# A change to a kernel

A Trainium2 kernel in raw Bass. Each change is traced through the code before it is run; then its result is given, and at the end why.

## The inputs

From the reference program:

~~~python
D_MODEL = 1024
BATCH = 1
SEQ = 512
DEPTH = 2
GRID_W = 64
CTX_LEN = 256
HEAD_DIM = 64
ROPE_THETA = 10000.0
EPS = 1e-6
Q_BLOCK = 128
A_Q_HEADS = 8
A_KV_HEADS = 2
A_WIDTH = A_Q_HEADS * HEAD_DIM
A_KV_WIDTH = A_KV_HEADS * HEAD_DIM
B_WIDTH = D_MODEL // 2
B_WINDOWS = (2, 4, 8, 16)
B_GROUPS = len(B_WINDOWS)
B_GROUP_W = B_WIDTH // B_GROUPS
EVEN_IN = A_WIDTH + 2 * A_KV_WIDTH + B_WIDTH
EVEN_MIX = A_WIDTH + B_WIDTH
C_Q_HEADS = 16
C_KV_HEADS = 4
C_WIDTH = C_Q_HEADS * HEAD_DIM
C_KV_WIDTH = C_KV_HEADS * HEAD_DIM
ODD_IN = C_WIDTH + 2 * C_KV_WIDTH
WINDOW = 128
N_SIDE = WINDOW // Q_BLOCK
BAND_BLOCKS = 2 * N_SIDE + 1
BAND_LEN = BAND_BLOCKS * Q_BLOCK
FFN_HIDDEN = int(math.ceil(8 * D_MODEL / 3 / 256)) * 256
N_EVEN = (DEPTH + 1) // 2
N_ODD = DEPTH // 2
NORM_EPS = 1e-6
A_HEADS = 8
A_NOPE = 64
A_ROPE = 32
A_KV_RANK = 128
A_V_DIM = 64
A_SCALE = (A_NOPE + A_ROPE) ** -0.5
IDX_HEADS = 8
IDX_DIM = 64
TOPK_MAX = 256
B_HEADS = 4
B_QK_DIM = 64
C_HEADS = 16
def setup_inputs(seed=0):
    out = dict(first_inputs(seed))
    for name, value in second_inputs(seed + 1).items():
        if name != "x":
            out[name + "_2"] = value
    return out
def setup_inputs(seed=0):
    import zlib
    import numpy as np
    out = dict(_drawn_inputs(seed))
    spreads = {}
    factors = {'g_pre_mix': 2.685,
     'we_q_gain': 8.0,
     'we_k_gain': 8.0,
     'wo_sink': 64.0,
     'norm_mix_2': 6.447,
     'norm_ffn_2': 6.014,
     'norm_final_2': 8.096,
     'ev_kv_gain_2': 8.0,
     'ev_lambda_2': 7.579,
     'ev_subln_2': 8.0,
     'od_cmp_pe_2': 4.639}
    for name, (base, spread) in spreads.items():
        noise = np.random.default_rng([zlib.crc32(name.encode()), seed]).standard_normal(out[name].shape)
        drawn = base * np.exp(spread * noise) if base else spread * noise
        out[name] = __import__('jax').numpy.asarray(drawn.astype(out[name].dtype))
    for name, factor in factors.items():
        out[name] = (out[name] * factor).astype(out[name].dtype)
    return out
~~~

## The kernel

This version passes the check below. Parts that the changes do not touch are left out, as marked.

~~~python
import math
from contextlib import ExitStack, contextmanager
import numpy as np
import concourse.bass as bass
from concourse import mybir
F32 = mybir.dt.float32
F32R = mybir.dt.float32r
BF16 = mybir.dt.bfloat16
ALU = mybir.AluOpType
ACT = mybir.ActivationFunctionType
AX = mybir.AxisListType
P = 128
D = 1024
DC = D // P
SEQ = 512
# ... lines 16 to 26 left out
CMP_N = 31
CMP_LEN = 32
CMP_STRIDE = 16
# ... lines 30 to 40 left out
    def __init__(self, eng, sem):
        self.eng, self.sem, self.n, self.i, self.per, self.base = eng, sem, 0, None, 0, 0
# ... lines 43 to 63 left out
    def __init__(self, nc, ctx):
        self.nc, self.ctx, self.total = nc, ctx, {}
        self.sems = {}
        self.counted = []
        self.slab_count = 0
        self.side_in = 0
        self.base0 = -(-nc.sbuf_base // 64) * 64
        self.stages = []
        self.row_uses = {}
# ... lines 73 to 77 left out
    def reserve(self, name, n):
        self.sem(name)
        if name not in self.counted:
            self.counted.append(name)
            self.total[name] = 1
        base = self.total[name]
        self.total[name] = base + n
        return base
# ... lines 86 to 95 left out
    def __init__(self, kit):
        self.kit = kit
        self.prev = self.next = None
        kit.stages.append(self)
# ... lines 100 to 110 left out
    def __init__(self, kit):
        super().__init__(kit)
        kit.reserve("w_lo_ready", 2)
        kit.reserve("slab_mm", 2)
        kit.reserve("psum_free0", 1)
        kit.reserve("psum_free1", 1)
        kit.reserve("o_free", 2)
# ... lines 118 to 123 left out
    def __init__(self, kit, cols, shift, groups, hi, lo, twice=False):
        self.kit, self.cols, self.shift, self.groups, self.hi, self.lo, self.twice = kit, cols, shift, groups, hi, lo, twice
        self.T = groups[-1][1]
        self.shift_at = (SEQ, TOK + 2) if twice else (self.T,)
        self.b = {n: kit.reserve(n, c) for n, c in (("pre_hi", DC), ("pre_lo", DC), ("mean_ready", 1), ("r_ready", 1))}
# ... lines 129 to 158 left out
        k, T = self.kit, self.T
# ... lines 160 to 163 left out
    def __init__(self, kit, w, cols_in, x_in, consts_in, rest_in, masks):
        super().__init__(kit)
        self.w, self.cols_in, self.x_in, self.consts_in, self.rest_in, self.masks = w, cols_in, x_in, consts_in, rest_in, masks
        for name in ("cols_in", "x_in", "consts_in", "rest_in", "silu_0", "silu_c", "mod_mm", "mod_row", "mod_turn", "mod_done", "x_sq", "x_acc"):
            kit.sem(name)
        for c in range(DC):
            kit.sem(f"mod_in{c}")
        self.pre = Pre(kit, kit.scale_mix[:, 0], kit.shift_mix[:, 0], X_CTX, kit.h_hi, kit.h_lo)
# ... lines 172 to 246 left out
        tiles = lambda t: t[:, 0:self.TILES, :].rearrange("p (j b) m -> p j b m", b=4)
# ... lines 248 to 268 left out
class ModRows:
    def __init__(self, kit, w, first, count, per, groups, parts, gated=False):
        self.kit, self.w, self.first, self.per, self.groups, self.parts = kit, w, first, per, groups, parts
        self.turns, self.ops = count // per, per * len(groups)
        self.double = not gated
        self.b_done = kit.reserve("mrow_done", self.turns)
        self.b_op = kit.reserve("mrow_op", self.turns * self.ops)
        self.uses = {}
        for s in range(2 if self.double else 1):
            for q in range(per):
                self.uses[s, q] = kit.row_uses.get((s, q), 0)
                kit.row_uses[s, q] = self.uses[s, q] + (self.turns // 2 if self.double else self.turns)
                kit.sem(f"mrow_in{s}{q}")
# ... lines 282 to 301 left out
    def finish(self, dve, chain):
        k = self.kit
        at = slice(self.first, self.first + self.turns * self.per)
# ... lines 305 to 319 left out
def means(pe, k, bank, squares, T, start=True, stop=True):
    for g, (t0, t1) in enumerate(((0, SEQ), (SEQ, T))[:1 + (T > SEQ)]):
        ins = pe.matmul(k.ps[:, bank + g, 0:t1 - t0], k.ones[:], squares[:, t0:t1], start=start, stop=stop, skip_group_check=True)
# ... lines 323 to 327 left out
    def __init__(self, kit, groups, cols, norm_cols, shift, hi, lo, twice=False):
        super().__init__(kit)
        self.groups, self.cols, self.T = groups, cols, groups[-1][1]
        kit.stages[-2].feed(self)
        self.b = {n: kit.reserve(n, c) for n, c in (("y_mean", 1), ("y_rstd", 1), ("gate_t", DC), ("gate_x", DC), ("sq_ready", DC), ("sq_used", DC - 1))}
        self.pre = Pre(kit, norm_cols, shift, groups, hi, lo, twice)
# ... lines 334 to 338 left out
        k, T, b = self.kit, self.T, self.b
# ... lines 340 to 354 left out
        k, T, b = self.kit, self.T, self.b
# ... lines 356 to 369 left out
    def __init__(self, kit, src, cols, dst):
        super().__init__(kit)
        self.src, self.cols, self.dst, self.T = src, cols, dst, SEQ
        kit.stages[-2].feed(self)
        self.b = {n: kit.reserve(n, 1) for n in ("y_mean", "y_rstd")}
# ... lines 375 to 379 left out
        k, b, T = self.kit, self.b, self.T
# ... lines 381 to 384 left out
class Linear(Stage):
    def __init__(self, kit, w, hi, lo, groups, mode, dst=None, segs=None, rows=None, norm=None, post=None, tiles=None, close=False, latent=()):
        super().__init__(kit)
        self.rows, self.norm, self.post = rows, norm, post
        self.step = 1 if close else 2
        self.few_rows = rows is not None and mode != "gated" and rows.turns < w.shape[0]
        self.order, self.beside, self.latent, self.to = tiles, None, latent, None
        self.feeds = False
        self.w, self.hi, self.lo, self.mode, self.dst = w, hi, lo, mode, dst
        self.tokens = groups
        self.M, self.KT, self.T = w.shape[0], w.shape[2] // P, groups[-1][1]
        self.shifted = norm is not None and norm.shift is not None
        self.halves = self.shifted and self.T == SEQ
        self.groups = [(0, SEQ // 2), (SEQ // 2, SEQ + 2)] if self.halves else ([(0, SEQ), (SEQ + 2, TOK + 4)] if norm.twice else [(0, SEQ), (SEQ, TOK + 2)]) if self.shifted else groups
        self.segs = segs or [(0, self.M, 1.0)]
        M = self.M
        self.n0 = kit.slab_count
        kit.slab_count += M
        self.b_hi = kit.reserve("w_hi_ready", M)
        self.b_lo = kit.reserve("w_lo_ready", M)
        self.b_mm = kit.reserve("slab_mm", M)
        for e in range(2):
            kit.reserve(f"psum_free{e}", (M + 1) // 2 if self.slot(0) == e else M // 2)
            kit.sem(f"raw_in{e}")
        self.b_silu = kit.reserve("silu_ready", M // 2 if mode == "gated" else 0)
        self.b_act = kit.reserve("act_ready", M // 2 if mode == "gated" else 0)
        self.b_su = kit.reserve("silu_used", M // 2 if mode == "gated" else 0)
        self.b_gate = kit.reserve("gate_in", M // 2 if mode == "gated" else 0)
        self.b_ev = kit.reserve("evicted", 2 * M if self.shifted and mode == "copy" else 0)
        if post:
            self.feed()
# ... lines 416 to 427 left out
    def feed(self, to=None):
        self.feeds, self.to = True, to
        self.b_out, self.b_sq, self.b_sum = (self.kit.reserve(n, self.M - int(n == "sq_used" and to is not None)) for n in ("tile_out", "sq_ready", "sq_used"))
    def square(self, act, m, e):
        k, T = self.kit, self.T
        act.activation(k.f_sq[:, e % 2, :T].unsqueeze(1), self.tile(m), ACT.Square, scale=D ** -0.5).then_inc(k.sems["sq_ready"], 1)
    def tile(self, m):
        m = self.order[m] if self.order else m
        return self.dst[:, bass.ds(m, 1) if not isinstance(m, int) else slice(m, m + 1), :self.T]
# ... lines 437 to 473 left out
    def empty(self, eng, scale, m, e, last=False):
        k, s, T = self.kit, self.slot(e), self.T
        eng.wait_ge(k.sems["slab_mm"], m + (self.b_mm + 1))
        dst, src = self.tile(m), self.main(s).unsqueeze(1)
        tokens = self.tokens
        if self.norm:
            r = k.n_r[:, :T].unsqueeze(1)
# ... lines 481 to 570 left out
        pairs, T = self.M // 2, self.T
# ... lines 572 to 596 left out
        ins = pool.tensor_tensor(k.w_lo[:, s, 0:self.KT * P], k.w_raw[:, s, 0:self.KT * P], k.w_hi[:, s, 0:self.KT * P].bitcast(F32), ALU.subtract)
# ... lines 598 to 647 left out
    def products(self, pe):
        k = self.kit
        def tile(m, i, e, parts=None, wait=lambda part, c: None):
# ... lines 651 to 654 left out
            for g, (t0, t1) in enumerate(self.columns(m) if self.latent else self.groups):
                low = g > 0
                for n, (part, c) in enumerate(parts):
# ... lines 658 to 661 left out
                    if g == 0:
                        wait(part, c)
# ... lines 664 to 672 left out
        if isinstance(a, Split):
            def wait(part, c):
# ... lines 675 to 679 left out
            tile(0, 0, 0, [(part, c) for part in (0, 2, 1) for c in order], wait)
# ... lines 681 to 715 left out
    def vector(self, dve, chain):
        k, T = self.kit, self.T
        if self.norm:
            dve.wait_ge(k.sems["r_ready"], self.norm.b["r_ready"] + 1)
        if self.mode == "gated":
# ... lines 721 to 723 left out
            with chain.loop(self.M // 2, 4 + (2 if self.shifted else 0)) as p:
# ... lines 725 to 744 left out
                at = bass.ds(p, 1) if not isinstance(p, int) else slice(p, p + 1)
                chain.mark(dve.tensor_copy(k.act_hi[:, at, :T], k.f_t[:, :T].unsqueeze(1)))
                dve.wait_ge(chain.sem, chain.value())
                dve.tensor_tensor(k.act_lo[:, at, :T], k.f_t[:, :T].unsqueeze(1), k.act_hi[:, at, :T].bitcast(F32), ALU.subtract).then_inc(k.sems["act_ready"], 1)
# ... lines 749 to 777 left out
class Rope(Stage):
    def __init__(self, kit, t, m0, m1, rot, table, hi=None, lo=None, lo0=0, T=SEQ):
        super().__init__(kit)
        self.t, self.m0, self.n, self.rot, self.table = t, m0, m1 - m0, rot, table
        self.hi, self.lo, self.lo0, self.T = hi, lo, lo0, T
        self.b_mm = kit.reserve("rot_mm", self.n)
        self.b_c = kit.reserve("rot_cos", self.n)
        self.b_a = kit.reserve("rot_sum", self.n)
        self.b_h = kit.reserve("rot_hi", self.n if lo is not None else 0)
        self.b_d = kit.reserve("rot_done", self.n if lo is not None else 0)
# ... lines 788 to 795 left out
    def at(self, m, first=None):
        first = self.m0 if first is None else first
        return bass.ds(m + first, 1) if not isinstance(m, int) else slice(first + m, first + m + 1)
# ... lines 799 to 807 left out
    def gpsimd(self, pool, chain):
        k = self.kit
        def body(m, e):
            self.before(pool, "rot_sum", self.b_a, m, 2)
            pool.tensor_tensor(k.rot_c[:, e % 2, :].unsqueeze(1), self.t[:, self.at(m), 0:SEQ], self.table[:, 0, :].unsqueeze(1), ALU.mult).then_inc(k.sems["rot_cos"], 1)
        self.turns(pool, body)
    def scalar(self, act, chain):
        k, T = self.kit, self.T
        if self.lo is None:
            return
        def body(m, e):
            if T > SEQ:
                self.before(act, "rot_done", self.b_d, m, 2)
                chain.link(act.activation(k.rot_q[:, e % 2, SEQ:T].unsqueeze(1), self.t[:, self.at(m), SEQ:T], ACT.Copy))
            act.wait_ge(k.sems["rot_sum"], m + (self.b_a + 1))
            act.activation(self.hi[:, self.at(m), 0:T], k.rot_q[:, e % 2, 0:T].unsqueeze(1), ACT.Copy).then_inc(k.sems["rot_hi"], 1)
        self.turns(act, body, chain if T > SEQ else None, 1)
    def vector(self, dve, chain):
        k, T = self.kit, self.T
        def low(m, e):
            dve.wait_ge(k.sems["rot_hi"], m + (self.b_h + 1))
            dve.tensor_tensor(self.lo[:, self.at(m, self.lo0), 0:T], k.rot_q[:, e % 2, 0:T].unsqueeze(1), self.hi[:, self.at(m), 0:T].bitcast(F32),
                              ALU.subtract).then_inc(k.sems["rot_done"], 1)
        def body(m, e):
# ... lines 832 to 835 left out
            if self.lo is None:
                dve.tensor_tensor(self.t[:, self.at(m), 0:SEQ], k.rot_s[:].unsqueeze(1), k.rot_c[:, e % 2, :].unsqueeze(1), ALU.add).then_inc(k.sems["rot_sum"], 1)
# ... lines 838 to 859 left out
    def __init__(self, kit, linear, rot, table, rot_c, tiles):
        self.kit, self.linear, self.rot, self.table, self.rot_c = kit, linear, rot, table, rot_c
        self.tiles = tiles
        linear.attach(self)
        self.b = {name: kit.reserve(name, len(tiles)) for name in ("rot_mm", "rot_cos", "rot_sum", "rot_done")}
        self.b["rot_hi"] = kit.reserve("rot_hi", sum("lo" in tile for tile in tiles))
# ... lines 866 to 897 left out
        S = self.kit.sems
# ... lines 899 to 931 left out
    def __init__(self, kit, linear, rot, table, rot_c, tiles, first_v, v_tok, keys):
        super().__init__(kit, linear, rot, table, rot_c, tiles)
        self.first_v, self.v_tok, self.keys = first_v, v_tok, keys
        self.b_keys = kit.reserve("keys_moved", 2)
        self.b_turned, self.b_tok = kit.reserve("v_turned", 4), kit.reserve("v_tok_in", 4)
# ... lines 937 to 980 left out
class CompressBeside(RopeBeside):
    BANKS = (4, 5)
    GATES, MAIN, SMALL = slice(0, 192), slice(192, 320), slice(320, 384)
    SCORES, TURNED, OUT, PAIRS, FIRST = 2, 3, 6, 8, 11
    def __init__(self, kit, linear, rot, table, rot_c, tiles, w1, w1_in, first_v, toks, q0):
        super().__init__(kit, linear, rot, table, rot_c, tiles)
        self.q0 = q0
        self.q_tile = [self.at(9 + n) for n in range(self.PAIRS)]
# ... lines 989 to 995 stand in the diff
    def pair(self, n):
        return n if 0 <= n < self.PAIRS else None
    def head(self, n):
        return 8 * (n // 4) + n % 4
    def cmp_out(self, pe, n):
# ... lines 1001 to 1004 left out
        for a in range(2):
            rows = slice(32 * a, 32 * a + 32)
# ... lines 1007 to 1016 left out
    def cmp_scores(self, pe, n):
        k = self.kit
        pe.wait_ge(*self.count("rot_hi", self.split_no(self.q_tile[n])))
        pe.wait_ge(*self.count2("comp_out", 1))
        if n >= 1:
            pe.wait_ge(*self.count2("cs_sub", n))
        for qi in range(QT):
            out = k.ps[:, self.SCORES, qi * 64:qi * 64 + 64]
            pe.matmul(out, k.qkv2[:, self.q0 + n, qi * P:(qi + 1) * P], k.k_cmp[:, n // 4, :], start=True, stop=False, skip_group_check=True)
            ins = pe.matmul(out, k.ident_b, k.cmp_mask[:, qi, :], start=False, stop=True, skip_group_check=True)
        ins.then_inc(k.sems["cs_mm"], 1)
    def cmp_soft(self, dve, chain, n):
        k, S = self.kit, self.kit.sems
        bc = lambda ap: ap.unsqueeze(2).to_broadcast([P, 8, 32])
# ... lines 1031 to 1046 left out
    def bank7(self, cols):
        return self.kit.ps[:, 7, cols]
    def tensor(self, pe, m):
        super().tensor(pe, m)
        k, S = self.kit, self.kit.sems
        if m == 7:
            pe.wait_ge(*self.count2("gate_sig", 1))
            for t in range(QT):
                ins = pe.transpose(self.bank7(slice(48 * t, 48 * t + 48)), self.linear.tile(4)[0:48, 0, t * P:(t + 1) * P], k.ident[0:48, 0:48])
            ins.then_inc(S["gate_turned"], 1)
        if m in (8, 9):
            kind = m - 8
            if kind == 0:
                pe.wait_ge(S["side_in"], self.w1_in)
                pe.wait_ge(S["doubled"], self.b_dbl + 16 * 8)
                pe.wait_ge(*self.count2("gates_in", 1))
            else:
# ... lines 1064 to 1074 stand in the diff
        if m == 11:
            self.values_out(pe)
        for step, lag in ((self.cmp_out, 2), (self.cmp_turn, 1), (self.cmp_scores, 0)):
            n = self.pair(m - self.FIRST - lag)
# ... lines 1079 to 1081 left out
        if v >= 0:
            self.is_out(pe, m - 1)
            if v == 0:
                pe.wait_ge(*self.count2("comp_out", 2))
            else:
                pe.wait_ge(*self.count2("v_tok_in", v))
            for t in range(QT):
                ins = pe.transpose(self.bank7(slice(t * P, (t + 1) * P)), self.linear.tile(m - 1)[:, 0, t * P:(t + 1) * P], k.ident[:])
# ... lines 1090 to 1096 stand in the diff
        ins.then_inc(k.sems["comp_out_mm"], 1)
    def values_out(self, pe):
        k = self.kit
        pe.wait_ge(*self.count2("comp_gel", 2))
        pe.wait_ge(*self.count2("comp_out", 1))
        for g in range(4):
            ins = pe.matmul(k.ps[32 * (g % 2):32 * (g % 2) + 32, 7, (g // 2) * HD:(g // 2 + 1) * HD], k.gel[:, g, :], k.w2[:, 1, :], start=True, stop=True, skip_group_check=True)
        ins.then_inc(k.sems["comp_out_mm"], 1)
    def scalar(self, act, chain, m):
        super().scalar(act, chain, m)
        k, S = self.kit, self.kit.sems
        if m == 6:
            act.wait_ge(*self.count("rot_sum", 2))
            self.is_out(act, 3)
            for kind in range(2):
                for e in range(2):
                    rows = slice(64 * e, 64 * e + 64)
                    src = k.qkv2[rows, 8 + 2 * kind:10 + 2 * kind, :]
                    act.dma_start(k.kc2[kind][0:64, e:4:2, :], src).then_inc(S["doubled"], 16)
                    act.dma_start(k.kc2[kind][64:128, e:4:2, 0:SEQ - 1], src[:, :, 1:SEQ]).then_inc(S["doubled"], 16)
        if m == 7:
            self.is_out(act, 4)
            gates = self.linear.tile(4)[0:48, 0, :]
# ... lines 1120 to 1126 stand in the diff
                           bias=k.pe_term[:, kind:kind + 1]).then_inc(S["comp_gel"], 1)
        n = self.pair(m - self.FIRST - 2)
        if n is not None:
            act.wait_ge(*self.count2("cs_sub", n + 1))
            act.activation(k.c_s[:, n % 2], k.c_s[:, n % 2], ACT.Exp).then_inc(S["cs_exp"], 1)
    def vector(self, dve, chain, m):
        super().vector(dve, chain, m)
        k, S = self.kit, self.kit.sems
        if m == 0:
            dve.memset(k.gel[:, :, CMP_N:32], 0.0)
            chain.link(dve.memset(k.k_cmp[:], 0.0))
        if m == 7:
# ... lines 1139 to 1148 stand in the diff
                rows = slice(64 * a, 64 * a + 64)
                ins = dve.tensor_scalar(k.k_cmp[rows, :, 32 * a:32 * a + 32], k.ps[rows, 7, self.SMALL].rearrange("p (g n) -> p g n", n=32), HD ** -0.5, None, ALU.mult)
            ins.then_inc(S["comp_out"], 1)
        if m == 11:
            dve.wait_ge(*self.count2("comp_out_mm", 2))
            dve.tensor_copy(k.v_cmp[:], k.ps[0:64, 7, 0:128]).then_inc(S["comp_out"], 1)
# ... lines 1155 to 1165 left out
        if 0 <= v < 4:
            dve.wait_ge(*self.count2("v_turned", v + 1))
            dve.tensor_copy(self.toks[v // 2][:, :, (v % 2) * P:(v % 2 + 1) * P], self.bank7(slice(0, SEQ)).rearrange("p (t c) -> p t c", c=P)).then_inc(S["v_tok_in"], 1)
class ModBeside:
    def __init__(self, kit, linear, w, turns, loads, others=(), last=False):
        self.kit, self.linear, self.w, self.turns, self.loads, self.others, self.last = kit, linear, w, turns, loads, others, last
        self.made = set()
        linear.attach(self)
        for name in ("wide_in0", "wide_in1", "wide_used", "wide_row", "wide_turn"):
            kit.sem(name)
    def tensor(self, pe, m):
        k, S, n = self.kit, self.kit.sems, self.turns.get(m)
        if n is not None and n not in self.made:
            self.made.add(n)
            pe.wait_ge(S[f"wide_in{n % 2}"], 16 * (n // 2 + 1))
            for j in range(4):
                ins = pe.matmul(k.ps[32 * j:32 * j + 32, 7, :], k.silu_c[:, n, :], k.wide_ring[:, n % 2, j * 512:(j + 1) * 512],
                                start=(n == 0), stop=(n == DC - 1), skip_group_check=True)
# ... lines 1184 to 1189 left out
    def scalar(self, act, chain, m):
        k, S = self.kit, self.kit.sems
# ... lines 1192 to 1195 left out
        if m == 2:
            for dst, src in self.others:
                act.dma_start(dst, src).then_inc(S["side_in"], 16)
# ... lines 1199 to 1208 left out
        tiles = lambda t: t[:, first:first + 16, :].rearrange("p (j b) m -> p j b m", b=4)
# ... lines 1210 to 1213 left out
class FrontBeside:
    N, VALUES, HALVES = 5, 5, ((0, 0), (1, 1), (0, 1))
    def __init__(self, kit, first, linear, wide, rot, table, hi, lo, v_tok, keys, loads):
        self.kit, self.linear, self.wide, self.rot, self.table, self.hi, self.lo, self.v_tok = kit, linear, wide, rot, table, hi, lo, v_tok
        self.first, self.keys, self.loads = first, keys, loads
        kit.sem("side_in")
        kit.side_in += 16 * len(loads)
        linear.beside = self
        self.b = {name: kit.reserve(name, n) for name, n in (
            ("head_sq", 5), ("head_sum", 5), ("head_std", 5), ("head_rstd", 5), ("head_spread", 5), ("head_n", 5), ("rot_mm", 5), ("rot_cos", 5), ("rot_sum", 5), ("rot_hi", 5), ("rot_done", 5),
            ("v_turned", 1), ("keys_moved", 2))}
# ... lines 1225 to 1232 left out
    def cols(self, n):
        return slice(12 * (n % 2), 12 * (n % 2) + 12)
# ... lines 1235 to 1239 left out
        k, S = self.kit, self.kit.sems
# ... lines 1241 to 1271 left out
    def scalar(self, act, chain, m):
        k, S = self.kit, self.kit.sems
# ... lines 1274 to 1276 left out
        if m == self.linear.M + 1:
            for dst, src in self.loads:
                act.dma_start(dst, src).then_inc(S["side_in"], 16)
# ... lines 1280 to 1314 left out
        k, S = self.kit, self.kit.sems
# ... lines 1316 to 1351 left out
class LatentBeside(RopeBeside):
    BANKS = (6, 7)
    PAIRS, ROUNDS, LATENT, NOPE, VALUES = 4 * QT, TOPK // 8, 6, 8, 22
    def __init__(self, kit, linear, rot, table, rot_c, tiles, loaded, w_uk):
        super().__init__(kit, linear, rot, table, rot_c, tiles)
        self.loaded, self.w_uk = loaded, w_uk
        self.b_uk = kit.dma_count("uk_in", 1)
        self.b2 = {name: kit.reserve(name, n) for name, n in (
            ("iw_turned", 1), ("iw_in", 1), ("idx_mm", self.PAIRS), ("idx_relu", self.PAIRS), ("idx_acc", self.PAIRS),
            ("ckv_sq", 1), ("ckv_mean", 1), ("ckv_r", 1), ("ckv_n", 1), ("ckv_turned", 1), ("ckv_tok", 1),
            ("lat_mm", 4), ("lat_in", 4), ("vb_turned", 4), ("vb_in", 4), ("lam_dots", 1), ("lam_exp", 1))}
    def count2(self, name, n):
        return self.kit.sems[name], self.b2[name] + n
# ... lines 1365 to 1368 left out
    def tensor(self, pe, m):
        super().tensor(pe, m)
        k, S = self.kit, self.kit.sems
# ... lines 1372 to 1376 left out
        if 4 <= m < 8:
            j = m - 4
            pe.wait_ge(*self.count("rot_sum", j + 2))
            for qi in range(QT):
# ... lines 1381 to 1386 left out
                for a in range(2):
                    rows = slice(64 * a, 64 * a + 64)
# ... lines 1389 to 1400 left out
        if 0 <= i < 4:
# ... lines 1402 to 1406 left out
            for a in range(2):
                rows = slice(64 * a, 64 * a + 64)
# ... lines 1409 to 1420 left out
    def scalar(self, act, chain, m):
        super().scalar(act, chain, m)
        k, S = self.kit, self.kit.sems
# ... lines 1424 to 1445 left out
        if 0 <= v < 4:
            act.wait_ge(*self.count2("vb_turned", v + 1))
            act.activation(k.qkv2[:, 22 + v, :], k.ps[:, 5, :], ACT.Copy).then_inc(S["vb_in"], 1)
    def gpsimd(self, pool, m):
        if m == 2:
            pool.wait_ge(self.kit.sems["side_in"], self.loaded)
        super().gpsimd(pool, m)
    def vector(self, dve, chain, m):
        k, S = self.kit, self.kit.sems
        if m == 0:
            dve.wait_ge(S["side_in"], self.loaded)
# ... lines 1457 to 1467 left out
        if m == 8:
            dve.wait_ge(*self.count2("idx_acc", self.PAIRS))
            for qi in range(1, QT):
                d = slice(qi * P, (qi + 1) * P)
# ... lines 1472 to 1488 left out
        if m == 12:
# ... lines 1490 to 1492 left out
            dve.tensor_scalar(k.subln[:, 1:2], k.subln[:, 0:1], 1.0 - LAM_INIT, None, ALU.mult)
# ... lines 1494 to 1513 left out
    def __init__(self, kit, batches):
        super().__init__(kit)
        self.batches = batches
        self.b_t = kit.reserve("tp_ready", len(batches))
        self.b_f = kit.reserve("tp_free", len(batches))
        self.b_h = kit.reserve("tp_hi", sum(1 for b in batches if b[3]))
# ... lines 1520 to 1546 left out
    def __init__(self, kit, J, batches, scores, tiles, slots, pv, prepare, marks, finish, pt, spread=False, sink=None, unroll=False, queries=None, meanwhile=None):
        super().__init__(kit)
        self.pt, self.unroll, self.meanwhile = pt, unroll or J <= 2, meanwhile
        self.wide = max(len(tiles(unit[1])) for batch in batches for unit in batch) * P > 512
        self.slots_qk, self.by_qk, self.by_max = (2, 2, 2) if self.wide else (4, 3, 2)
        self.queries = queries
        self.b_q = kit.reserve("q_staged", 4 * J * len(batches) if queries else 0)
        self.J, self.batches, self.scores = J, batches, scores
        self.tiles, self.slots, self.pv, self.prepare, self.marks, self.finish = tiles, slots, pv, prepare, marks, finish
        self.spread, self.sink = spread, sink
        self.units = [(a, qi, n, i, tr) for n, batch in enumerate(batches) for a, qi, i, tr in batch]
        self.U, self.B, self.Z = len(self.units), len(batches), len(batches[0])
        assert self.U % 2 == 0 and self.B % 2 == 0
        self.ca = [int(tr) for *_, tr in self.units]
        self.cb = [int(tr and len(tiles(qi)) > 1) for _, qi, _, _, tr in self.units]
        n = J * self.U
        self.b = {s: kit.reserve(s, c) for s, c in (
            ("scores_ready", n), ("neg_max", n), ("probs_ready", n), ("prepared", n), ("tr_a", J * sum(self.ca)), ("tr_b", J * sum(self.cb)),
            ("pt_a", J * sum(self.ca)), ("pt_b", J * sum(self.cb)), ("pv_ready", J * self.B), ("o_free", J * self.B),
            ("spread_ready", J * self.B * int(spread)))}
# ... lines 1567 to 1633 left out
        k, S = self.kit, self.kit.sems
# ... lines 1635 to 1676 left out
        k, S = self.kit, self.kit.sems
# ... lines 1678 to 1724 left out
        k, S = self.kit, self.kit.sems
# ... lines 1726 to 1757 left out
    def __init__(self, kit, J, scores, pv, prepare, finish, pt, one=False, spread=False, adds=None):
        super().__init__(kit)
        self.spread = spread
        self.J, self.N, self.B, self.scores, self.pv, self.prepare, self.finish, self.pt, self.one, self.adds = J, J * QT, J * 2, scores, pv, prepare, finish, pt, one, adds
        self.b = {s: kit.reserve(s, c) for s, c in (
            ("scores_ready", self.N), ("neg_max", self.N), ("probs_ready", self.N), ("prepared", self.N),
            ("tr_a", 0 if one else self.N), ("pt_a", 0 if one else self.N), ("tr_b", self.N), ("pt_b", self.N),
            ("pv_ready", self.B), ("spread_ready", self.B if spread else 0), ("o_free", self.B),
            ("part_ready", self.B if adds else 0), ("part_used", self.B if adds else 0))}
# ... lines 1767 to 1783 left out
        k, S = self.kit, self.kit.sems
# ... lines 1785 to 1820 left out
        k, S = self.kit, self.kit.sems
# ... lines 1822 to 1849 left out
        k, S = self.kit, self.kit.sems
# ... lines 1851 to 1878 left out
class Load(Stage):
    def __init__(self, kit, loads, wait=True):
        super().__init__(kit)
        self.wait = wait
        self.loads = loads
        self.b = kit.side_in
        kit.side_in += 16 * len(loads)
        kit.sem("side_in")
    def scalar(self, act, chain):
        for dst, src in self.loads:
            act.dma_start(dst, src).then_inc(self.kit.sems["side_in"], 16)
        if self.wait:
            act.wait_ge(self.kit.sems["side_in"], self.b + 16 * len(self.loads))
class Scale(Stage):
    def __init__(self, kit, steps):
        super().__init__(kit)
        self.steps = steps
# ... lines 1896 to 1904 stand in the diff
    def col(self, i, q):
        at = (i * (self.T // P) + q) * self.g
        return slice(at, at + self.g)
    def scalar(self, act, chain):
        k, S, T = self.kit, self.kit.sems, self.T
# ... lines 1910 to 1916 left out
    def tensor(self, pe):
        k, S, T = self.kit, self.kit.sems, self.T
        for i in range(len(self.tiles)):
            pe.wait_ge(S["hn_sq"], self.b["hn_sq"] + i + 1)
# ... lines 1921 to 1926 stand in the diff
                pe.wait_ge(S["hn_done"], self.b["hn_done"] + i - 1)
            spread_columns(pe, k, self.spread(i), k.hn_rcol[:, self.col(i, 0).start:self.col(i + 1, 0).start], self.g, T).then_inc(S["hn_spread"], 1)
    def spread(self, i):
        return flat(self.kit.ps[:, 2 + 2 * (i % 2):4 + 2 * (i % 2)])
    def vector(self, dve, chain):
        k, S, T = self.kit, self.kit.sems, self.T
        n = self.col(len(self.tiles), 0).start
        dve.wait_ge(S["hn_std"], self.b["hn_std"] + 1)
        dve.reciprocal(k.hn_rcol[:, 0:n], k.hn_col[:, 0:n]).then_inc(S["hn_rstd"], 1)
# ... lines 1936 to 1941 stand in the diff
        self.jobs = jobs
        self.b_m = kit.reserve("job_mm", len(jobs))
        self.b_f = kit.reserve("job_free", len(jobs))
        self.b_h = kit.reserve("job_hi", sum(1 for j in jobs if j[2]))
    def tensor(self, pe):
        k, S = self.kit, self.kit.sems
# ... lines 1948 to 1954 left out
        k, S = self.kit, self.kit.sems
# ... lines 1956 to 1960 left out
        k, S, h = self.kit, self.kit.sems, 0
# ... lines 1962 to 1967 left out
def window_means(k, u, loads):
    def part(pool, chain, g, n):
        if g == 0 and n == 0:
            pool.wait_ge(k.sems["side_in"], loads)
# ... lines 1972 to 1989 left out
    def __init__(self, kit, tiles, in_place=False, chunks=()):
        super().__init__(kit)
        self.chunks = list(chunks)
        self.tiles, self.in_place = tiles, in_place
        self.b = kit.reserve("split_hi", len(tiles))
        self.b_lo = kit.reserve("split_lo", len(tiles))
    def scalar(self, act, chain):
        k, S = self.kit, self.kit.sems
# ... lines 1998 to 2010 left out
        k, S = self.kit, self.kit.sems
# ... lines 2012 to 2015 left out
    def __init__(self, kit, out, src):
        super().__init__(kit)
        self.out, self.src = out, src
        kit.sem("stored")
# ... lines 2020 to 2023 left out
    def __init__(self, kit, act_part):
        super().__init__(kit)
        self.act_part = act_part
    def scalar(self, act, chain):
        self.act_part(act, chain)
def memory(kit):
# ... lines 2030 to 2054 left out
    k.qkv2, k.qkv2_hi = at("qkv2", [P, 26, SEQ], F32, A), at("qkv2_hi", [P, 26, SEQ], F32R, A)
# ... lines 2056 to 2086 left out
    k.w_uv = at("w_uv", [P, 8, HD], F32, A + 53248)
# ... lines 2088 to 2094 left out
    k.kc2 = [at(f"kc2{n}", [P, 4, SEQ], F32, o) for n, o in enumerate((H + 32768, H + 40960))]
# ... lines 2096 to 2123 left out
    k.kv_gain, k.subln = small("kv_gain", [P, 1]), small("subln", [P, 2])
# ... lines 2125 to 2135 left out
    k.w1k, k.w1v = (at(n, [P, CMP_LEN // 2, P], F32, c[0] + o) for n, o in (("w1k", 0), ("w1v", 8192)))
# ... lines 2137 to 2148 left out
    k.pe = small("pe", [P, 2, CMP_LEN // 2])
    k.pe_term = small("pe_term", [P, 2])
# ... lines 2151 to 2158 left out
    T, (h_hi, h_lo) = cols, h
# ... lines 2160 to 2168 left out
def plan(k, d):
    ds = lambda j, at=0, n=1: slice(at + j, at + j + n) if isinstance(j, int) else bass.ds(j + at, n)
    dsx = lambda j, mul, at, n: slice(j * mul + at, j * mul + at + n) if isinstance(j, int) else bass.ds(j * mul + at, n)
# ... lines 2172 to 2174 left out
    rest = [
# ... lines 2176 to 2179 left out
        (k.kv_gain[:], d["kv_gain"]), (k.subln[:, 0:1], d["subln"]), (k.lam[:], d["lam"]), (k.pe[:], d["pe"]), (k.w2[:], d["w2"])]
# ... lines 2181 to 2193 left out
    def queries(hi, lo, tile, lo_tile, col0=0, width=256):
        def of(j, n):
            c = slice(col0 + width * n, col0 + width * n + width)
            return hi[:, ds(j, tile), c], lo[:, ds(j, lo_tile), c]
        return of
    def stacked_scores(pe, s, a, q0, keys, regions, masks=()):
        for c, t0, width in regions:
            for part in range(2):
                ins = pe.matmul(s[:, c:c + width], k.qs[:, a, q0:q0 + P], keys[:, part, t0:t0 + width], start=(part == 0), stop=(part == 1 and not masks), skip_group_check=True)
        for c, mask in masks:
            ins = pe.matmul(s[:, c:c + P], k.ident_b, mask, start=False, stop=True, skip_group_check=True)
        return ins
    def pair_pv(v, terms, pt, units):
        def pv(pe, o, j, n):
            made = [lambda i=i, a=a: pe.matmul(o[64 * a:64 * a + 64, 256 + i * P:256 + (i + 1) * P],
                                               k.rinv[:, units(n, a, i):units(n, a, i) + 1].to_broadcast([P, HD]), k.ident[:],
                                               start=True, stop=True, skip_group_check=True)
                    for i in range(2) for a in range(2)]
            return made + [lambda i=i, a=a, slot=slot, t=t, c0=c0, c1=c1: pe.matmul(
                o[64 * a:64 * a + 64, c0:c1], v(a, t), pt[:, n % 2, a, slot, c0:c1], start=(i == 0), stop=True, skip_group_check=True)
                for i, (slot, t, c0, c1) in enumerate(terms(n)) for a in range(2)]
        return pv
    def times_spread(dst):
        def finish(dve, chain, o, j, n):
            return dve.tensor_tensor(dst(j, n), o[:, 0:256].unsqueeze(1), k.spread[:].unsqueeze(1), ALU.mult)
# ... lines 2219 to 2237 left out
    Attend(k, 4, [four(0), four(1)],
# ... lines 2239 to 2242 left out
           queries=queries(k.qkv_hi, k.lo_0, 0, 0), meanwhile=window_means(k, k.u_tiles, k.side_in))
# ... lines 2244 to 2276 left out
        tiles, regions, masks = window_tiles(qi), [], []
# ... lines 2278 to 2287 left out
    def sinks(j, a):
        at = slice(8 * (j // 4) + 4 * a + j % 4, 8 * (j // 4) + 4 * a + j % 4 + 1)
# ... lines 2290 to 2295 left out
    Load(k, [(k.table[:, 0], d["table64"]), (k.table[:, 1], d["table32"])], wait=False)
    latent_in = k.side_in
# ... lines 2298 to 2302 left out
    ev_in = Linear(k, d["ev_in"], *k.ha, X_ONLY, "copy", k.qkv2,
# ... lines 2304 to 2309 left out
    def scores_latent(pe, s, turn, qi):
        j, half = turns2[turn]
        n, q = (qi + 1) * P, slice(qi * P, (qi + 1) * P)
        for a in range(2):
            pe.matmul(s[:, a, :], k.qlat[:, 4 * j + 2 * half + a, q], k.ckv_s[:, 0:n], start=True, stop=False, skip_group_check=True)
        for a in range(2):
            at = 32 * (2 * half + a)
            rows = slice(at, at + 32)
            pe.matmul(s[:, a, :], k.qkv2[rows, 12 + j, q], k.qkv2[rows, 1, 0:n], start=False, stop=False, skip_group_check=True, tile_position=(at, 0))
        for a in range(2):
            ins = pe.matmul(s[:, a, :], k.ident_b, k.chosen[:, qi, 0:n], start=False, stop=True, skip_group_check=True)
        return ins
    def scaled(dve, chain, rinv, probs, turn, qi):
        return dve.tensor_tensor(probs, probs, rinv.unsqueeze(2).to_broadcast([P, 2, (qi + 1) * P]), ALU.mult)
    def latent_pv(pe, o, b):
        both = o.rearrange("p (a q) -> p a q", a=2)
        for i, (slot, t, c0, c1) in enumerate(causal_terms(b % 2)):
            ins = pe.matmul(both[:, :, c0:c1], k.ckv_tok[:, t, :], k.pt_pair[:, b % 2, :, slot, c0:c1], start=(i == 0), stop=True, skip_group_check=True)
        return ins
    def latent_out(dve, o, b):
        first = 4 + 4 * turns2[b // 2][0] + 2 * turns2[b // 2][1]
        return dve.tensor_copy(k.qkv2[:, first:first + 2, 256 * (b % 2):256 * (b % 2) + 256], o.rearrange("p (a q) -> p a q", a=2))
    PairAttend(k, len(turns2), scores_latent, latent_pv, scaled, latent_out, k.pt_pair)
    def paired_scores(pe, s, qi, q_hi, q_lo, k_hi, k_lo):
        q, n = slice(qi * P, (qi + 1) * P), (qi + 1) * P
        for i, (lhs, rhs) in enumerate(((q_hi, k_hi), (q_hi, k_lo), (q_lo, k_hi))):
            for a in range(2):
                rows = slice(64 * a, 64 * a + 64)
                pe.matmul(s[:, a, :], lhs[rows, q], rhs[rows, 0:n], start=(i == 0), stop=False, skip_group_check=True)
        for a in range(2):
            ins = pe.matmul(s[:, a, n - P:n], k.ident_b, k.causal, start=False, stop=True, skip_group_check=True)
# ... lines 2341 to 2345 left out
    def diff_pv(pe, o, b):
        j, n = b // 2, b % 2
        for i, (slot, t, c0, c1) in enumerate(causal_terms(n)):
            ins = pe.matmul(o[:, c0:c1], k.qkv2[:, 22 + j, t * P:(t + 1) * P], k.pt_one[:, b % 2, 0, slot, c0:c1], start=(i == 0), stop=True, skip_group_check=True)
# ... lines 2350 to 2361 stand in the diff
    odd = Pre(k, k.gains2[:, 1], None, X_ONLY, *k.ha)
    ffn(2, X_ONLY, k.hb, pre, post=odd)
    od_in = Linear(k, d["od_in"], *k.ha, X_ONLY, "copy", k.qkv2, [(0, 5, 1.0), (5, 9, HD ** -0.5), (9, 21, 1.0)], norm=odd, tiles=OD_TILES, close=True)
    keys_at = ((12, 8), (13, 9), (16, 10), (17, 11))
    CompressBeside(k, od_in, k.rot_b[:], k.table[:, 0], k.rot_c3,
                   [{"slab": m} for m in range(2)]
                   + [{"slab": 5 + n, "hi": k.qkv2_hi[:, hi, :], "lo": k.lo_3[:, lo, :]} for n, (hi, lo) in enumerate(keys_at)]
                   + [{"slab": 9 + m, "plain": k.qkv2[:, m, :], "hi": k.q_hi[:, m, :], "lo": k.lo_3[:, m, :]} for m in range(8)],
                   (k.w1k, k.w1v), w1_in, 17, (k.vs_tok, k.vw_tok), 0)
    turns3 = [(kind, grp, j) for kind in range(2) for grp in range(2) for j in range(4)]
    def scores3(pe, s, turn, qi):
        kind, grp, j = turns3[turn]
        hi, lo = keys_at[2 * kind + grp]
        return paired_scores(pe, s, qi, k.q_hi[:, 4 * grp + j, :], k.lo_3[:, 4 * grp + j, :], k.qkv2_hi[:, hi, :], k.lo_3[:, lo, :])
    def gated(dve, chain, rinv, probs, turn, qi):
        kind, grp, j = turns3[turn]
        first = (8 * grp + j) * 3 + kind + 1
        return dve.tensor_tensor(rinv, rinv, k.gates[:, qi, first:first + 13:12], ALU.mult)
    def pv3(pe, o, b):
        kind, grp, j = turns3[b // 2]
        n, v_tok = b % 2, (k.vs_tok, k.vw_tok)[kind]
        for i in range(2):
            for a in range(2):
                at = 8 * (b // 2 % 2) + 2 * (2 * n + i) + a
                pe.matmul(o[64 * a:64 * a + 64, 256 + i * P:256 + (i + 1) * P], k.rinv[:, at:at + 1].to_broadcast([P, HD]), k.ident[:], start=True, stop=True, skip_group_check=True)
        for i, (slot, t, c0, c1) in enumerate(causal_terms(n)):
            for a in range(2):
                ins = pe.matmul(o[64 * a:64 * a + 64, c0:c1], v_tok[:, t, (2 * grp + a) * HD:(2 * grp + a + 1) * HD], k.pt_pair[:, b % 2, a, slot, c0:c1],
                                start=(i == 0), stop=True, skip_group_check=True)
        return ins
    def add_part(pool, b):
        kind, grp, j = turns3[b // 2]
# ... lines 2394 to 2403 left out
def uv_job(k, c, w_in):
    def mms(pe, ps):
        pe.wait_ge(k.sems["side_in"], w_in)
        for h in (2 * c, 2 * c + 1):
            rows = slice(64 * (h % 2), 64 * (h % 2) + 64)
            yield pe.matmul(ps[rows, 0, :], k.w_uv[:, h, :], k.qkv2[:, 4 + h, :], start=True, stop=True)
# ... lines 2410 to 2415 left out
        k.ps = ctx.enter_context(nc.psum_tensor("ps", [P, 8, 512], F32))
# ... lines 2417 to 2468 left out
def tables():
# ... lines 2470 to 2494 left out
    cmp_ok = (n[None, None, :] * CMP_STRIDE + CMP_LEN - 1 <= tt[:, :, None]) & (n < CMP_N)
# ... lines 2496 to 2501 left out
    return {
# ... lines 2503 to 2507 left out
        "cmp_valid": (tt >= CMP_LEN - 1).astype(f), "eps": np.full((P, 1), EPS, f),
        "inv_cnt": np.ascontiguousarray(np.broadcast_to(inv, (P, 4, TOK))),
    }
def layout(i):
# ... lines 2512 to 2544 left out
    o["subln"] = np.ascontiguousarray(i["ev_subln_2"][0][:, None])
    o["w_uk"] = np.ascontiguousarray(i["ev_w_uk_2"][0].reshape(4, P, P).transpose(1, 0, 2))
    o["w_uv"] = np.ascontiguousarray(i["ev_w_uv_2"][0].transpose(1, 0, 2))
# ... lines 2548 to 2551 left out
    o["pe"] = np.ascontiguousarray(i["od_cmp_pe_2"][0].reshape(2, CMP_LEN // 2, P).transpose(2, 0, 1))
    for n, w1 in zip(("w1k", "w1v"), i["od_cmp_w1_2"][0]):
        o[n] = np.ascontiguousarray(w1.reshape(CMP_LEN // 2, P, P).transpose(1, 0, 2))
# ... lines 2555 to 2566 left out
def kernel(**inputs):
# ... lines 2568 to 2571 left out
    d = {n: nc.dram_tensor("in_" + n, a.shape, mybir.dt.from_np(a.dtype), kind="ExternalInput").ap() for n, a in arrays.items()}
    d["out"] = nc.dram_tensor("out", (P, DC, SEQ), F32, kind="ExternalOutput").ap()
# ... lines 2574 to 2577 left out
~~~

## The check

Each version is built for the chip and then run in the instruction-level simulator with its race detector on. The run must end, and the outputs must be finite and agree with the reference within bounds. A version can fail by a data race, a semaphore race, a deadlock, NaN or inf, wrong values, a read of memory that it has not written, or a refusal by the build. The simulator fills memory that was never written with NaN and refuses most reads of bytes that still belong to an earlier tile.

## Change 1, to the kernel above

~~~diff
--- before.py
+++ after.py
@@ -989,7 +989,7 @@
         self.w1, self.w1_in, self.first_v, self.toks = w1, w1_in, first_v, toks
         self.b_dbl = kit.dma_count("doubled", 8)
         self.b2 = {name: kit.reserve(name, n) for name, n in (
-            ("gate_sig", 1), ("gate_turned", 1), ("gates_in", 1), ("comp_mm", 2), ("comp_pe", 2), ("comp_gel", 2), ("comp_out_mm", 2), ("comp_out", 2),
+            ("gate_sig", 1), ("gate_turned", 1), ("gates_in", 1), ("comp_mm", 2), ("comp_gel", 2), ("comp_out_mm", 2), ("comp_out", 2),
             ("v_turned", 4), ("v_tok_in", 4), *((name, self.PAIRS) for name in ("cs_mm", "cs_sub", "cs_exp", "cs_p", "cs_tr", "cs_pt", "cs_pv", "cs_out")))}
     def count2(self, name, n):
         return self.kit.sems[name], self.b2[name] + n
@@ -1064,11 +1064,8 @@
                 pe.wait_ge(*self.count2("comp_gel", 1))
             out = self.bank7(self.MAIN).rearrange("p (g n) -> p g n", n=32)[:, :, 0:CMP_N]
             for l in range(CMP_LEN // 2):
-                pe.matmul(out, self.w1[kind][:, l, :], k.kc2[kind][:, :, 2 * l:2 * l + CMP_STRIDE * (CMP_N - 1) + 1:CMP_STRIDE],
+                ins = pe.matmul(out, self.w1[kind][:, l, :], k.kc2[kind][:, :, 2 * l:2 * l + CMP_STRIDE * (CMP_N - 1) + 1:CMP_STRIDE],
                           start=(l == 0), stop=(l == CMP_LEN // 2 - 1), skip_group_check=True)
-            for l in range(CMP_LEN // 2):
-                ins = pe.matmul(self.bank7(slice(500, 501)), self.w1[kind][:, l, :], k.pe[:, kind, l:l + 1],
-                                start=(l == 0), stop=(l == CMP_LEN // 2 - 1), skip_group_check=True)
             ins.then_inc(S["comp_mm"], 1)
         if m == 10:
             self.keys_out(pe)
@@ -1090,7 +1087,6 @@
             ins.then_inc(S["v_turned"], 1)
     def keys_out(self, pe):
         k = self.kit
-        pe.wait_ge(*self.count2("comp_pe", 2))
         for g in range(4):
             rows = slice(64 * (g % 2), 64 * (g % 2) + 64)
             ins = pe.matmul(k.ps[rows, 7, 320 + (g // 2) * 32:352 + (g // 2) * 32], k.w2[:, 0, :], k.gel[:, g, :], start=True, stop=True, skip_group_check=True)
@@ -1120,7 +1116,7 @@
             act.activation(gates, gates, ACT.Sigmoid).then_inc(S["gate_sig"], 1)
         if m in (10, 11):
             kind = m - 10
-            act.wait_ge(*self.count2("comp_pe", kind + 1))
+            act.wait_ge(*self.count2("comp_mm", kind + 1))
             if kind == 1:
                 act.wait_ge(*self.count2("comp_out", 1))
             act.activation(k.gel[:, :, 0:CMP_N], self.bank7(self.MAIN).rearrange("p (g n) -> p g n", n=32)[:, :, 0:CMP_N], ACT.Gelu_apprx_tanh,
@@ -1139,10 +1135,6 @@
             dve.wait_ge(*self.count2("gate_turned", 1))
             chain.link(dve.tensor_copy(k.gates[:], self.bank7(self.GATES).rearrange("p (t h) -> p t h", h=48)))
             dve.tensor_tensor(k.gate_cmp[:], k.gates[:], k.cmp_valid[:].unsqueeze(2).to_broadcast([P, QT, 48]), ALU.mult).then_inc(S["gates_in"], 1)
-        if m in (8, 9):
-            kind = m - 8
-            dve.wait_ge(*self.count2("comp_mm", kind + 1))
-            dve.tensor_copy(k.pe_term[:, kind:kind + 1], self.bank7(slice(500, 501))).then_inc(S["comp_pe"], 1)
         if m == 10:
             dve.wait_ge(*self.count2("comp_out_mm", 1))
             for a in range(2):
@@ -1896,9 +1888,11 @@
     def vector(self, dve, chain):
         self.steps(dve, chain)
 class HeadNorm(Stage):
-    def __init__(self, kit, tiles, n, T):
+    def __init__(self, kit, tiles, n, T, terms=None):
         super().__init__(kit)
         self.tiles, self.n, self.T, self.g = tiles, n, T, P // n
+        self.terms = terms
+        self.b_terms = kit.reserve("pe_terms", 1 if terms else 0)
         self.block = kit.block2[:, 0:P:HD] if n == HD else kit.ones[:, 0:1]
         c = len(tiles)
         self.b = {s: kit.reserve(s, m) for s, m in (("hn_sq", c), ("hn_sum", c), ("hn_std", 1), ("hn_rstd", 1), ("hn_spread", c), ("hn_done", c))}
@@ -1921,6 +1915,13 @@
             for q in range(T // P):
                 ins = pe.matmul(k.ps[:, 0, self.col(i, q)], k.hn_sq[:, i % 2, q * P:(q + 1) * P], self.block, start=True, stop=True)
             ins.then_inc(S["hn_sum"], 1)
+        if self.terms:
+            w1, loaded = self.terms
+            pe.wait_ge(S["side_in"], loaded)
+            for kind in range(2):
+                for l in range(CMP_LEN // 2):
+                    ins = pe.matmul(k.ps[:, 6 + kind, 0:1], w1[kind][:, l, :], k.pe[:, kind, l:l + 1], start=(l == 0), stop=(l == CMP_LEN // 2 - 1))
+            ins.then_inc(S["pe_terms"], 1)
         pe.wait_ge(S["hn_rstd"], self.b["hn_rstd"] + 1)
         for i in range(len(self.tiles)):
             if i >= 2:
@@ -1936,6 +1937,9 @@
         for i, (t, gain) in enumerate(self.tiles):
             dve.wait_ge(S["hn_spread"], self.b["hn_spread"] + i + 1)
             dve.scalar_tensor_tensor(t, t, gain, self.spread(i)[:, :T], ALU.mult, ALU.mult).then_inc(S["hn_done"], 1)
+        if self.terms:
+            dve.wait_ge(S["pe_terms"], self.b_terms + 1)
+            dve.tensor_copy(k.pe_term[:].unsqueeze(2), k.ps[:, 6:8, 0:1])
 class Products(Stage):
     def __init__(self, kit, jobs):
         super().__init__(kit)
@@ -2350,12 +2354,12 @@
         return ins
     PairAttend(k, 4, lambda pe, s, j, qi: paired_scores(pe, s, qi, k.qkv2_hi[:, 14 + j, :], k.lo_2[:, j, :], k.qkv2_hi[:, 18 + j, :], k.lo_2[:, 4 + j, :]),
                diff_pv, prepare_diff, lambda dve, o, b: dve.tensor_copy(k.qkv2[:, 14 + b // 2, 256 * (b % 2):256 * (b % 2) + 256], o[:, 0:256]), k.pt_one, one=True)
+    Load(k, [(k.w1k[:], d["w1k"]), (k.w1v[:], d["w1v"])], wait=False)
+    w1_in = k.side_in
     Load(k, [(k.w_uv[:], d["w_uv"])], wait=False)
     uv_in = k.side_in
-    HeadNorm(k, [(k.qkv2[:, 14 + m, :], k.subln[:, 1:2]) for m in range(4)], P, SEQ)
+    HeadNorm(k, [(k.qkv2[:, 14 + m, :], k.subln[:, 1:2]) for m in range(4)], P, SEQ, ((k.w1k, k.w1v), w1_in))
     Products(k, [uv_job(k, c, uv_in) for c in range(4)])
-    Load(k, [(k.w1k[:], d["w1k"]), (k.w1v[:], d["w1v"])], wait=False)
-    w1_in = k.side_in
     Split(k, [(k.qkv2[:, 14 + m, :], *in_ha(4 + m)) for m in range(4)], chunks=range(4, 8))
     pre = Pre(k, k.gains2[:, 2], None, X_ONLY, *k.hb)
     Linear(k, d["ev_out"], *k.ha, X_ONLY, "add", k.x, post=pre)
~~~

### Trace

1. Hunks in order.
 - `b2` loses the two `comp_pe` counts.
 - `CompressBeside.tensor` at m 8 and 9 loses the 16 one-column matmuls into bank 7 column 500. `comp_mm` now rides on the main matmul.
 - `keys_out` loses its wait on `comp_pe` 2.
 - The Gelu on ACT waits on `comp_mm` instead of `comp_pe`.
 - The DVE copy from column 500 to `pe_term` goes.
 - `HeadNorm` takes `terms`, reserves `pe_terms`, and adds 32 PE matmuls into banks 6 and 7, column 0, behind a `side_in` wait.
 - `HeadNorm.vector` adds a wait and a copy of `k.ps[:, 6:8, 0:1]` into `pe_term`.
 - In `plan`, the `w1k`/`w1v` load moves from after `Products` to before the `w_uv` load, and `HeadNorm` gets `((k.w1k, k.w1v), w1_in)`.

2. Removed `comp_pe`. Does any wait on it remain? The printed uses were `keys_out`, the ACT Gelu and the DVE increment, and all three are changed. `count2` looks names up in `b2`, and no printed line still asks for `comp_pe`. This closes for the printed code.

3. Does `comp_mm` still cover the main product? For kind 0, `ins` is now the matmul with l = 15, the last of l = 0..15, and it carries `then_inc(S["comp_mm"], 1)`. Matmuls complete in program order, so the count means all 16 are done. ACT at m = 10 waits for `kind + 1` = 1, and at m = 11 for 2.
 - PE at m = 9 waits on `comp_gel` 1 before overwriting `MAIN`. ACT's Gelu for kind 0 stands in ACT's m = 10 part, and that wait is in the passing code, so the engines' m values are offset. The edit adds nothing that ACT needs from a later PE step.

4. `keys_out` lost `comp_pe` 2. What did that wait guard? It kept the column-500 matmuls and the DVE read of column 500 in bank 7 apart from the key matmuls, which write columns 320 to 383 of the same bank. Both parties are gone. `keys_out` still needs `gel` from ACT for kind 0. PE's m = 9 branch passed `comp_gel` 1 earlier in its own order, and that value comes from the Gelu itself. So `gel` is written, and ACT has left bank 7.
 - The Gelu for kind 1 reads bank 7 while `keys_out` writes it. ACT holds it with `act.wait_ge(*self.count2("comp_out", 1))`, and `comp_out` 1 follows `comp_out_mm` 1 on DVE. That pair stays apart. PE's `values_out` waits for `comp_gel` 2.

5. `pe_term` is now written in `HeadNorm` on DVE without an increment and read by ACT many stages later. Who orders it? VectorE is strict FIFO, and later DVE increments (`comp_out`, for example) come after it. Before the kind-0 Gelu, PE at m = 8 waits on `gates_in` 1, which is a DVE increment issued after the copy. `comp_mm` then carries the order to ACT. This closes by `gates_in`.

6. Legality of the new operands. Each output `k.ps[:, 6 + kind, 0:1]` is one fp32 column in one bank, and the group opens with `start=(l == 0)` and closes at l = 15. Contraction is 128 partitions, `w1[kind][:, l, :]` is [128, 128] and `k.pe[:, kind, l:l + 1]` is [128, 1], the same operands as the removed matmuls. The copy is [128, 2, 1] to [128, 2, 1], with the PSUM source stepping one bank within the partition. That is an element step along the partition, and one tensor input comes from PSUM. `k.pe` is in `rest`, loaded in the opening stage. These are legal.

7. Banks 6 and 7. Could the earlier `PairAttend` still use them? PE has passed the four `hn_sq` waits. Tile 3 of those squares `qkv2[:, 17]`, which `lambda dve, o, b` writes for b = 6 and 7, so the DVE reads of `o` are past if the ACT squares wait for them; those ACT lines are left out. Which banks `Products` writes is in lines 1948 to 1954, also left out. Spread 3 on PE needs only `hn_done` 2, while the new DVE copy comes after `hn_done` 4. Whether `Products` meets banks 6 and 7 before that copy cannot be read here.

8. The region of the moved load. `w1k` and `w1v` stand at `c[0]` and `c[0] + 8192`, and `c` is left out. The ACT DMA is now issued once ACT has finished `PairAttend`, no longer behind `HeadNorm` and `Products`. What else lives in `c[0]` is not printed, so no finding rests on this.

9. The `side_in` arithmetic. Let the total before these loads be S. `Load(k, [(k.w1k...), (k.w1v...)], wait=False)` makes `kit.side_in` S + 32, so `w1_in` = S + 32. `Load(k, [(k.w_uv...)], wait=False)` makes it S + 48, so `uv_in` = S + 48. ACT runs the three `dma_start` calls, each with `then_inc(..., 16)`, and neither stage waits for them. PE then has `pe.wait_ge(S["side_in"], loaded)` with `loaded` = S + 32.
 - Can S + 32 be reached without `w1v` being complete? Three DMAs are in flight, worth 48 increments. `w1k` 16, `w1v` 0 to 15 and `w_uv` up to 16 add up to at least 32 with `w1v` partly landed. For example 16 + 8 + 8 = 32.
 - The sizes point that way: `w1k` and `w1v` hold 16·128·4 = 8192 bytes per partition each, and `w_uv` holds 8·64·4 = 2048.

10. Does issue order on the ACT queue save it? The Trainium skill's DMA page says completion is not FIFO per issuing engine, and that two in-flight DMAs sharing one semaphore can let an intermediate wait pass before the earlier one has landed. On HWDGE, the sequencer also posts the unused engines' increments at once. So nothing orders the `w_uv` increments after the `w1` ones.
 - Does any wait stand between the issue of `w_uv` and that of the `w1` loads? None that waits for the `w1` loads: `wait=False` on both, and `Load.scalar` does nothing else.

11. Was the old order free of this? Before, `w_uv` went first and PE waited for `uv_in`, its own total. The `w1` loads came after the ACT part of `Products`, and the `w1_in` wait was then the sum of all issued loads. The intermediate threshold with a later DMA in flight is new with this change. The later `w1_in` wait at m = 8 stands after PE has passed `uv_in` = S + 48, and is harmless.

12. Weighing. The wait for S + 32 can be met by `w_uv`'s increments in place of `w1v`'s, whatever the timing of a given run, so a detector that looks at which increments can satisfy a wait would object on every schedule. A stale read of `w1v` is its consequence. The bank 6/7 and `c[0]` hazards are possible but rest on unprinted lines. The forecast is a semaphore race on `side_in` at the new wait in `HeadNorm.tensor`.

Verdict before the run: it fails with a semaphore race (chance of passing: 15 in 100).

### Result

The version failed with a semaphore race.

~~~text
SemaphoreRace: PE (I-8389) waits for semaphore $143 side_in >= 96, which can be met by Activation (I-14693) (incremented it to 80), Activation (I-14694) (incremented it to 96) and also by Activation (I-14694) (incremented it to 96), Activation (I-14699) (incremented it to 112): on hardware the wait may pass after either.
~~~

## Trying a fix

Step 9 found this: `w1_in` is the message's 96, I-14693 and I-14694 are likely the `w1k` and `w1v` DMAs (80, 96), and I-14699 likely the uncounted `w_uv` (112). Taking `w1_in` after both `Load` stages makes `HeadNorm` count all three DMAs.

~~~diff
--- before.py
+++ after.py
@@ -2356,7 +2356,6 @@
                diff_pv, prepare_diff, lambda dve, o, b: dve.tensor_copy(k.qkv2[:, 14 + b // 2, 256 * (b % 2):256 * (b % 2) + 256], o[:, 0:256]), k.pt_one, one=True)
     Load(k, [(k.w1k[:], d["w1k"]), (k.w1v[:], d["w1v"])], wait=False)
-    w1_in = k.side_in
     Load(k, [(k.w_uv[:], d["w_uv"])], wait=False)
-    uv_in = k.side_in
+    w1_in = uv_in = k.side_in
     HeadNorm(k, [(k.qkv2[:, 14 + m, :], k.subln[:, 1:2]) for m in range(4)], P, SEQ, ((k.w1k, k.w1v), w1_in))
     Products(k, [uv_job(k, c, uv_in) for c in range(4)])
~~~

Both thresholds become 112, the sum of everything issued up to that point, so no uncounted increment is in flight at the `HeadNorm` wait. `CompressBeside` again waits for the total it had before the change. The cycle risk is small, because `w_uv` is issued without waiting for PE's part of `HeadNorm`. What remains is a hidden data race: over the `c[0]` bytes now loaded earlier, or over banks 6 and 7 between the `pe_term` copy and `Products`. Chance of passing: 73 in 100.

The patched version passed the check.

The run confirms that counting all three DMAs removes the race, and that no second fault showed in the check; the patched version was not run on a chip. The patch cures the fault and keeps the moved load and the `HeadNorm` products. It gives up one overlap: PE now waits there for `w_uv` too, which those products do not read. `Products` already waited for the same total.

## Why change 1 failed

Between DMAs on one semaphore, where the waiting engine has not already passed that count, an increment that a wait did not count is safe only when it is ordered after that wait, or after the increments that the wait counted; the `w_uv` increment was neither. The Trainium skill's DMA page gives the ground: DMAs in flight on one semaphore can fill each other's counts.

Before the change, the `w_uv` load came first and the `w1` loads stood after `Products`. ACT likely reached them only after PE's wait for `uv_in`; those lines are left out.

A chip would be exposed: PE could multiply `w1k` or `w1v` bytes not yet landed, as the DMA page measured for a shared semaphore. No chip run is shown.

The trace in hindsight. The forecast before the first run was right, and steps 9 and 10 decided it; both hold. The message pairs whole increments of 16, while step 9 split them per engine; the DMA page supports the split.

Steps 7 and 8 rested on left-out lines: the banks `Products` uses and what lives at `c[0]`. The patched version keeps the bank 6 and 7 matmuls and the early `w1` load unchanged, so the check found no fault there; that settles nothing for a chip. Step 11's account of the old order relied partly on unprinted waits; the old code passed the check.

To carry over. When a load is moved next to other unwaited loads on a shared DMA semaphore, check for each wait whose count its engine has not already passed that every DMA increment it does not count is ordered after the wait, or after the increments that it counts. Being issued later on the same queue gives neither order.
